# A change to a kernel

A Trainium2 kernel in raw Bass. Each change is traced through the code before it is run; then its result is given, and at the end why.

## The inputs

From the reference program:

~~~python
D_MODEL = 1024
BATCH = 1
SEQ = 512
DEPTH = 1
N_META = 16
EPS = 1e-6
D_FF = 2816
MLA_HEADS = 8
MLA_Q_RANK = 256
MLA_KV_RANK = 128
MLA_NOPE = 64
MLA_ROPE = 32
MLA_V = 64
ROPE_THETA = 10000.0
Q_BLOCK = 128
GDN_HEADS = 8
GDN_DK = 64
GDN_DV = 64
CONV_K = 4
CHUNK = 64
SPLITS = (MLA_Q_RANK, MLA_KV_RANK, MLA_ROPE,
          GDN_HEADS * GDN_DK, GDN_HEADS * GDN_DK, GDN_HEADS * GDN_DV,
          GDN_HEADS, GDN_HEADS, GDN_HEADS * GDN_DV,
          D_MODEL, D_MODEL)
D_IN = sum(SPLITS)
GDN_CONV_CH = 2 * GDN_HEADS * GDN_DK + GDN_HEADS * GDN_DV
HEAD_DIM = 64
D_MIX = D_MODEL
A_HEADS = D_MIX // 2 // HEAD_DIM
A_KV = A_HEADS // 4
B_HEADS = D_MIX // 2 // HEAD_DIM
B_KV = B_HEADS // 4
D_A = A_HEADS * HEAD_DIM
D_B = B_HEADS * HEAD_DIM
KV_A = A_KV * HEAD_DIM
KV_B = B_KV * HEAD_DIM
N_HEADS_TOTAL = A_HEADS + B_HEADS
SWA_WINDOW = 128
ATTN_BLOCK = 128
CMP_LEN = 32
CMP_STRIDE = 16
CMP_HIDDEN = 256
SEL_LEN = 64
SEL_TOPK = 16
NSA_WINDOW = 512
NSA_Q_CHUNK = 32
def setup_inputs(seed=0):
    out = dict(first_inputs(seed))
    for name, value in second_inputs(seed + 1).items():
        if name != "x":
            out[name + "_2"] = value
    return out
def setup_inputs(seed=0):
    import zlib
    import numpy as np
    out = dict(_drawn_inputs(seed))
    spreads = {}
    factors = {'ffn1_norm': 5.821,
     'mix_norm': 4.563,
     'q_norm': 8.0,
     'kv_norm': 8.0,
     'gdn_norm': 7.908,
     'ffn2_norm': 7.483,
     'final_norm': 2.902,
     'b_ada_2': 8.0,
     'norm_gain_2': 5.818,
     'b_nsa_gate_2': 8.0,
     'q_gain_a_2': 8.0,
     'k_gain_a_2': 8.0,
     'sinks_2': 49.783,
     'q_gain_b_2': 8.0,
     'k_gain_cmp_2': 8.0,
     'k_gain_sel_2': 8.0,
     'k_gain_win_2': 8.0,
     'cmp_pos_k_2': 8.0,
     'cmp_pos_v_2': 3.282,
     'w_cmp_k1_2': 5.766,
     'w_cmp_k2_2': 5.322,
     'rel_bias_2': 4.322}
    for name, (base, spread) in spreads.items():
        noise = np.random.default_rng([zlib.crc32(name.encode()), seed]).standard_normal(out[name].shape)
        drawn = base * np.exp(spread * noise) if base else spread * noise
        out[name] = __import__('jax').numpy.asarray(drawn.astype(out[name].dtype))
    for name, factor in factors.items():
        out[name] = (out[name] * factor).astype(out[name].dtype)
    return out
~~~

## The kernel

This version passes the check below. Parts that the changes do not touch are left out, as marked.

~~~python
import math
from contextlib import ExitStack
import numpy as np
import concourse.bass as bass
from concourse import mybir
P = 128
D_MODEL, SEQ, N_META, D_FF = 1024, 512, 16, 2816
EPS = 1e-6
KD = D_MODEL // P
T1 = N_META + SEQ
HT = T1 // 2
NH = 8
FJ = D_FF // P
FH = FJ // 2
QT = SEQ // P
CH = 64
NCH = (T1 + 48) // CH
PAD = NCH * CH - T1
NU = 4 * NCH
UB = 6
NB = NU // UB
# ... lines 22 to 25 left out
SLOT = 2048
# ... lines 27 to 49 left out
TABS = {}
# ... lines 51 to 55 left out
    TABS[_name] = _n
    _n += _c
NTAB = _n
GROUPS = 4 + 3 * QT
def build(nc, io):
    f32, f32r = mybir.dt.float32, mybir.dt.float32r
    ALU, ACT, AX = mybir.AluOpType, mybir.ActivationFunctionType, mybir.AxisListType
    ctx = ExitStack()
    def sem(name):
        return ctx.enter_context(nc.semaphore(name))
# ... lines 66 to 80 left out
    WHI_AT = top[0]
# ... lines 82 to 84 left out
    TAB = place("TAB", [P, NTAB])
# ... lines 86 to 107 left out
    RSTD, SQ, _ = region(a_u, ("RSTD", [P, T1], f32), ("SQ", [P, KD, T1], f32))
    _, _, GH, GL, TANH, SILU, GF, ADA, SILUC, JUNK, SILUT, _ = region(
# ... lines 110 to 113 left out
    GHS, GLS, _ = region(a_u + size([P, T1]) + size([P, 48]), ("GHS", [P, FH, SEQ], f32r), ("GLS", [P, FH, SEQ], f32r))
    REV = TAB[0:16, TABS["oh"]:TABS["oh"] + 383]
    NROW = NCH * CH
# ... lines 117 to 119 left out
    RQ, RK, _ = region(a_u + 8 * size([P, T1]) + size([P, 3, T1]), ("RQ", [P, T1], f32), ("RK", [P, T1], f32))
# ... lines 121 to 124 left out
    VM, PB1, PTS1, PTM, DSB1, OTF1, NM1, RS1, RI1, NMF1, a_at1 = region(
# ... lines 126 to 129 left out
    RW, GPA, a_rw = region(a_at1, ("RW", [P, 3, NROW], f32), ("GPA", [P, 5, NU], f32))
# ... lines 131 to 133 left out
    GSQ, _ = region(a_tr - size([P, 8, T1]), ("GSQ", [P, 8, T1], f32))
    TR, a_prc = region(a_tr, ("TR", [40, 4, NROW], f32))
    EU, _ = region(a_tr, ("EU", U3, f32))
    PRC, GPB, _ = region(a_prc, ("PRC", [P, 12, NROW], f32), ("GPB", [P, NU], f32))
    CT1 = TAB[:, TABS["cos"]:TABS["cos"] + 2 * T1].rearrange("p (a b) -> p a b", a=2)
    GB, IT, VB, SV, SE, a_se = region(
# ... lines 140 to 142 left out
    IX, QX, a_qx = region(WHI_AT + 4 * SLOT, ("IX", U3, f32), ("QX", U3, f32))
    assert a_qx <= WLO_AT + 4 * SEQ
    VTANH, _ = region(arena + 2 * size(U3), ("VTANH", [P, 4, T1], f32))
    KDEC, TTT, KBG, TB, UMB, AB, a_ab = region(
# ... lines 147 to 149 left out
    VN, _ = region(a_qk + 3 * size(U3), ("VN", [P, 2, 4, CH], f32))
    UL2, UH2, _ = region(a_prc + 12 * size([P, NROW]) - 2 * size([P, KD, SEQ]), ("UL2", [P, KD, SEQ], f32r),
                         ("UH2", [P, KD, SEQ], f32r))
    GOH, GOL, OSQ, OR, ZT, _ = region(
# ... lines 154 to 163 left out
    XP, _ = region(a_oc - size([P, QT, SEQ]), ("XP", [P, 2, 16, 64], f32))
    HTN, HCT, _ = region(a_oc, ("HTN", [P, 256], f32), ("HCT", [P, 256], f32))
    CPT, _ = region(a_oc, ("CPT", [NCMP, 2, NH, P], f32))
# ... lines 167 to 170 left out
    KSQ, KRS, _ = region(a_psq, ("KSQ", [P, 32], f32), ("KRS", [P, 32], f32))
    PSQ, PRS = (TAB[:, TABS[x]:TABS[x] + 2 * SEQ].rearrange("p (a b) -> p a b", a=2) for x in ("cos", "lvl"))
    CPB, _ = region(a_v, ("CPB", [P, 4 * NH, NCMP], f32))
    YH, YL, _ = region(arena, ("YH", [P, KD, SEQ], f32r), ("YL", [P, KD, SEQ], f32r))
# ... lines 175 to 177 left out
    OB, YF, _ = region(a_v, ("OB", [P, SEQ], f32), ("YF", [P, SEQ], f32))
    DSB = KEEP[:, 0:SEQ]
    PS = ctx.enter_context(nc.psum_tensor("PS", [P, 8, 512], f32))
# ... lines 181 to 189 left out
    def units(t, b):
        return t[:, b * UB:(b + 1) * UB, :]
    def over(ap, n):
        return ap.unsqueeze(1).to_broadcast([P, n, CH])
    def along(ap, n, w=CH):
        return ap.unsqueeze(2).to_broadcast([P, n, w])
# ... lines 196 to 201 left out
    def joined(bank):
        return PS[:, bank:bank + 2, :].rearrange("p a b -> p (a b)")[:, 512 - HT:512 - HT + T1]
    def psum(bank, w):
        return joined(bank) if w > 512 else PS[:, bank, 0:w]
    def first_half(t, i):
        return t[:, 0, :].rearrange("p (a b) -> p a b", a=2)[:, :, i * KD // 2 * P:(i + 1) * KD // 2 * P]
    def load_h(eng, i):
        ks = slice(i * KD // 2, (i + 1) * KD // 2)
# ... lines 210 to 233 left out
    pt_ps, pt_rdy, pv_done = sem("probs_t_in_psum"), sem("probs_t_ready"), sem("values_done")
    o_free, gn_rdy, gf_rdy = sem("o_psum_free"), sem("gate_normed"), sem("hidden_ready")
    ot_f, ot_hi, ot_lo, sink_e = sem("o_t_ready"), sem("o_t_hi"), sem("o_t_lo"), sem("sink_exp_ready")
    cv_m, cv_c, cv_t, cv_s = sem("conv_taps_added"), sem("conv_done"), sem("conv_tanh"), sem("conv_silu")
    l_sq, l_ss, l_r = sem("qk_conv_squared"), sem("qk_conv_summed"), sem("qk_conv_logs")
# ... lines 239 to 245 stand in the diff
        "masked_ready", "a_in_psum", "a_ready", "update_in_psum", "inverse_updated"))
    uw_ps, u_rdy, w_rdy = sem("uw_in_psum"), sem("u_ready"), sem("w_ready")
    st_rdy, ws_ps, vn_rdy, sa_ps, o_ps, o_ev = (sem(x) for x in (
        "state_ready", "ws_in_psum", "v_new_ready", "state_add_in_psum", "delta_o_in_psum",
# ... lines 250 to 260 left out
    kc_ps, kc_f, kc_sq, kc_ss, kc_r, kc_rdy = (sem(x) for x in (
        "cmp_kv_psum", "cmp_kv_copied", "cmp_k_squared", "cmp_k_summed", "cmp_k_rstd", "cmp_k_ready"))
    cs_ps, cs_z, cs_e, cs_p, ct_ps, ct_ev, co_ps, co_rdy = (sem(x) for x in (
        "cmp_scores", "cmp_shifted", "cmp_exp", "cmp_probs", "cmp_probs_t", "cmp_probs_t_ready",
# ... lines 265 to 272 stand in the diff
        "far_min_ready"))
    U0, I0, G0 = 4 * NH, 4 * QT, QT
    class Chain:
        def __init__(self, eng, s):
# ... lines 277 to 288 left out
        after = chunk_width(ORDER[at_ + 1], 0) if at_ + 1 < len(ORDER) else 0
# ... lines 290 to 345 left out
    LATENT = [dict(g=g, qi=QT - 1 - g, j=j, w=P * (QT - g), n=N_META + P * (QT - g), last=j == 3)
# ... lines 347 to 355 left out
    def _(sp):
# ... lines 357 to 361 left out
        sp.dma_start(TAB[:, 0:TABS["cos"]], io["tabs"][:, 0:TABS["cos"]]).then_inc(ones_ld, 16)
        def load(name):
            def body(n, j, turn, slot, nxt):
# ... lines 365 to 372 left out
                if isinstance(n, int) and n == 1:
                    sp.dma_start(RELB[:, :], io["rel"]).then_inc(tab_ld, 16)
                    sp.dma_start(TAB[:, TABS["cos"]:], io["tabs"][:, TABS["cos"]:]).then_inc(tab_ld, 16)
            return body
        def spread_rows():
            sp.wait_ge(gt_d, 6)
            sp.dma_start(io["rows"][0], RW[B8, 0, :]).then_inc(row_st, 16)
            sp.dma_start(io["rows"][1], RW[A8, 1, :]).then_inc(row_st, 16)
            sp.wait_ge(row_st, 32)
# ... lines 382 to 386 left out
                                 bass.AP(io["rows"].tensor, (NH * i + p) * NROW, [[0, CH], [2 * NROW, 4], [1, NROW]]))\
# ... lines 388 to 403 left out
    def _(pool):
# ... lines 405 to 417 left out
        G2, G1 = nc.gpsimd.tensor_tensor, nc.gpsimd.tensor_scalar
        pool.wait_ge(gp_ev, 1)
        pool.wait_ge(kx_ld, 32)
        G2(EU[:, :, :], EU[:, :, :], along(GPA[:, 0, :], NU), ALU.subtract).then_inc(px_d, 1)
        pool.wait_ge(px_d, 1)
        G1(EU[:, :, :], EU[:, :, :], 16.0, None, ALU.min).then_inc(px_d, 1)
        pool.wait_ge(qx_ld, 32)
        pool.wait_ge(kn_ps, 9)
        G2(IX[:, :, :], QX[:, :, :], along(GPA[:, 0, :], NU), ALU.subtract).then_inc(px_d, 1)
        pool.wait_ge(px_d, 3)
# ... lines 428 to 433 stand in the diff
        pool.dma_start(W2C[:, :, :, :], io["w2"]).then_inc(w1_ld, 16)
        pool.wait_ge(rev_st, 32)
        pool.wait_ge(hc_ps, 1)
        pool.dma_start(DT[:, :, :], bass.AP(io["rev"].tensor, 127, [[383, P], [P * 384, 16], [1, 256]]))\
# ... lines 438 to 441 left out
    def _(pe):
        mm = nc.tensor.matmul
        def mm3(out, slot, c, hi, lo, first, last, w=P):
# ... lines 445 to 463 left out
        def relative_rows():
            pe.wait_ge(tab_ld, 32)
            pe.wait_ge(evac, START["f1d0"] - 1)
            mm(PS[0:16, 6, 0:383], RELB[:, :], TAB[0:32, TABS["oh"]:TABS["oh"] + 383], start=True,
# ... lines 468 to 565 left out
        pe.sem_inc(mm_done, 1)
# ... lines 567 to 585 left out
        pe.sem_inc(mm_done, 1)
        def per_token():
            pe.wait_ge(gt_d, 6)
            pe.wait_ge(vm_rdy, 5)
# ... lines 590 to 593 left out
            for t in range(4):
                last = mm(PS[:, 6, P + NCH * t:P + NCH * (t + 1)],
                          TAB[R8, TABS["sel"] + t * P:TABS["sel"] + (t + 1) * P],
                          RW[R8, 2, CH - 1:NROW:CH], start=True, stop=True)
            last.then_inc(gp_ps, 1)
        def cvu(group, u, p):
            t, n = divmod(u, NCH)
            return PRC[CH * p:CH * (p + 1), 4 * group + t, n * CH:(n + 1) * CH]
        def qk_products(b):
            for r in range(UB):
                u = b * UB + r
# ... lines 605 to 616 stand in the diff
                if i < n:
                    x, s = LATENT[i], i % 2
                    if i == 0:
                        pe.wait_ge(vm_rdy, 4)
# ... lines 621 to 635 left out
                if 0 <= i - 2 < n:
                    x, s = LATENT[i - 2], i % 2
# ... lines 638 to 653 left out
                if 0 <= i - 3 < n:
# ... lines 655 to 659 left out
                    if x["j"] == 0 and x["g"]:
                        pe.wait_ge(o_free, x["g"])
# ... lines 662 to 671 left out
                    last.then_inc(pv_done, 1)
# ... lines 673 to 681 left out
        def pair_attention():
            n = len(PAIRS)
            for i in range(n + 3):
# ... lines 685 to 699 left out
                if 0 <= i - 2 < n:
                    x, s = PAIRS[i - 2], i % 2
                    for p in range(2):
                        pe.wait_ge(exp_rdy, U0 + 2 * (i - 2) + p + 1)
                        if i >= 3:
                            pe.wait_ge((pt_rdy, pc_rdy1)[p], I0 + i - 2)
# ... lines 706 to 719 left out
                if 0 <= i - 3 < n:
                    x, s = PAIRS[i - 3], (i - 3) % 2
                    pe.wait_ge(pt_rdy, I0 + i - 2)
                    pe.wait_ge(pc_rdy1, I0 + i - 2)
                    if x["j"] == 0 and x["group"]:
                        pe.wait_ge(o_free, G0 + x["group"])
                    tiles_ = x["w"] // P
                    for t in range(tiles_):
                        for p in range(2):
                            rows = slice(CH * p, CH * (p + 1))
# ... lines 730 to 732 left out
                    last.then_inc(pv_done, 1)
        pe.wait_ge(kr_rdy, NH)
        pe.wait_ge(k_act, NH)
        latent_attention()
        def un(t, u, p):
# ... lines 738 to 760 stand in the diff
                    i = SIDE * (LEVELS * g + lv) + x
                    pe.wait_ge(um_rdy, i + 1)
                    if lv == 0:
                        if g:
# ... lines 765 to 767 left out
                    for r in range(UB):
                        for p in range(2):
                            rows = slice(CH * p, CH * (p + 1))
                            last = mm(PS[rows, 2 * x, r * CH:(r + 1) * CH], UMB[rows, x, r, :],
                                      TAB[rows, TABS["i64"]:TABS["i64"] + CH] if lv == 0 else
                                      TB[rows, x, r, :], start=True, stop=True)
                    last.then_inc(a_ps, 1)
                for x in range(SIDE if lv else 0):
# ... lines 776 to 779 left out
                    for r in range(UB):
                        u = b * UB + r
                        for p in range(2):
                            rows = slice(CH * p, CH * (p + 1))
# ... lines 784 to 789 left out
            for x in range(SIDE):
                b = SIDE * g + x
                pe.wait_ge(t_rdy, SIDE * (LEVELS * (g + 1) - 1) + x + 1)
                pe.wait_ge(vb_rdy, b + 1)
                for r in range(UB):
                    u = b * UB + r
                    for p in range(2):
                        rows = slice(CH * p, CH * (p + 1))
                        mm(PS[rows, 2 * x, r * CH:(r + 1) * CH], un(TTT, u, p), un(VB, u, p),
# ... lines 799 to 802 left out
        pe.wait_ge(u_rdy, NB)
        pe.wait_ge(w_rdy, NB)
# ... lines 805 to 991 left out
        def last_product(n, j, turn, slot, nxt):
            pe.wait_ge(lo_rdy, n + 2)
            pe.wait_ge(evac, n - 1)
            for ks in (range(4), range(4, KD)):
                pe.wait_ge(ot_lo, G0 + 2 * QT - (1 if ks[0] == 0 else 0))
# ... lines 997 to 1003 left out
    def _(act):
        A = nc.scalar.activation
        chain = Chain(act, act_chain)
        def hi_part(n, slot, turn, w):
            if w:
# ... lines 1009 to 1011 left out
                A(WHI[:, slot, 0:w], RAW[:, slot, 0:w], ACT.Copy).then_inc(hi_rdy, 1)
        def next_hi(n, turn, slot, nxt):
            hi_part(n + 1, 1 - slot, turn + slot, nxt)
        def rstd(out, sums, d, scale=1.0, eps=0):
# ... lines 1016 to 1019 left out
        def row_factors(v):
            c0, w = NORMS[v]
            act.wait_ge(ss_done, TURN[v])
            if v == 0:
                r = RSTD[:, :].rearrange("p (b e n) -> p e b n", b=2, e=2)
                for e in range(2):
                    last = A(r[:, e, :, :], PS[:, e:4:2, e * HT:e * HT + T1 // 4], ACT.Ln, bias=CST[:, 0:1],
                             scale=1.0 / D_MODEL)
                chain(last)
                A(RSTD[:, :], RSTD[:, :], ACT.Exp, scale=-0.5).then_inc(rstd_rdy, 1)
# ... lines 1030 to 1035 left out
        def ffn(f, c0, w):
            for half in range(2):
                m0 = f * FJ + half * FH - START[f"f{f + 1}u{half}"]
                def up(n, j, turn, slot, nxt):
# ... lines 1040 to 1047 left out
                    A(TANH[:, slot, 0:w], SILU[:, slot, 0:w], ACT.Tanh, scale=0.5).then_inc(tanh_rdy, 1)
                    act.wait_ge(gf_rdy, q + 1)
                    A(hidden(f)[0][:, j, 0:w], GF[:, slot, 0:w], ACT.Copy).then_inc(gh_rdy, 1)
# ... lines 1051 to 1068 left out
        A(first_half(WHI, 0), first_half(RAW, 0), ACT.Copy).then_inc(hi_rdy, 1)
# ... lines 1070 to 1072 left out
        A(first_half(WHI, 1), first_half(RAW, 1), ACT.Copy).then_inc(hi_rdy, 1)
# ... lines 1074 to 1080 left out
        A(SILUT[:, :], SILUC[:, :], ACT.Tanh, scale=0.5).then_inc(ct_rdy, 1)
        ready_for_rstd()
        ffn(0, 0, T1)
        def conv_tanh(c):
            for t in (2 * c - 4, 2 * c - 3):
                act.wait_ge(cv_c, t + 1)
                if t >= 2:
                    act.wait_ge(cv_s, t - 1)
                A(CTT[:, t % 2, :], CT[:, t % 2, :], ACT.Tanh, scale=0.5).then_inc(cv_t, 1)
        def conv_squares(c):
            t = 2 * c - 4
            act.wait_ge(cv_s, t + 2)
            A(GSQ[:, t:t + 2, :], PRC[:, t:t + 2, PAD:], ACT.Square).then_inc(l_sq, 2)
        def latents(j):
# ... lines 1095 to 1098 left out
            if j == 4:
                act.wait_ge(gt_d, 1)
                A(TR[R8, 2:4, :], TR[R8, 2:4, :], ACT.Exp).then_inc(gt_a, 1)
                A(CST[R8, 2:3], COL[R8, COLS["alog"]:COLS["alog"] + 1], ACT.Exp).then_inc(gt_a, 1)
# ... lines 1103 to 1108 left out
            if j == 5:
                act.wait_ge(c_f, 1)
                A(CHI[:, :, :], CF[:, :, :], ACT.Copy).then_inc(c_hi, 1)
# ... lines 1112 to 1124 left out
        for h in range(NH):
            A(KH[CH:96, h, :], KROT[CH:96, 0, :], ACT.Copy).then_inc(kr_rdy, 1)
# ... lines 1127 to 1129 left out
        for i, rows in enumerate((R8, A8)):
            A(RW[R8, i, PAD:].rearrange("p (b n) -> p b n", b=2), PS[rows, 4:6, 0:HT], ACT.Ln,
              bias=CST[rows, 4 + i:5 + i], scale=64.0 if i == 0 else 1.0).then_inc(l_r, 1)
        chain(A(CST[:, 3:4], EPS_AP, ACT.Exp))
        scale = -float(96) ** -0.5
        for i, t in enumerate((2, 3, 0, 1)):
            act.wait_ge(uq_ps, 4 + i + 1)
            for p in range(2):
                A(QH[0:CH, 2 * t + p, :], PS[CH * p:CH * (p + 1), 4 + t, 0:SEQ], ACT.Copy,
                  scale=scale).then_inc(q_act, 1)
        for i, t in enumerate((0, 1, 3, 2)):
            act.wait_ge(kn_ps, i + 1)
# ... lines 1142 to 1147 stand in the diff
                if 0 <= i - 2 < n:
                    w, s = LATENT[i - 2]["w"], i % 2
                    act.wait_ge(pt_ps, 2 * (i - 2) + 1)
                    if i >= 4:
                        act.wait_ge(pv_done, i - 3)
                    A(PTS1[:, s, 0, 0:w], PS[:, 4, 0:w], ACT.Copy)
                    act.wait_ge(pt_ps, 2 * (i - 2) + 2)
                    A(PTM[:, s, :, :], PS[0:N_META, 7, 0:2 * P].rearrange("m (p q) -> m p q", p=2), ACT.Copy)\
                        .then_inc(pt_rdy, 1)
                if i < n:
                    x, s = LATENT[i], i % 2
                    for p in range(2):
                        c = 2 * i + p
# ... lines 1161 to 1166 stand in the diff
                    if g:
                        act.wait_ge(o_free, g)
                    A(DSB1[:, :], PS[:, 7, :], ACT.Copy).then_inc(den_rdy, 1)
                if i == 6:
                    act.wait_ge(gt_d, 8)
                    A(GPB[:, :], GPA[:, 3, :], ACT.Exp).then_inc(gp_x, 1)
                    A(GPA[:, 1:3, :], GPA[:, 1:3, :], ACT.Exp).then_inc(gp_x, 1)
                    A(GPA[:, 4, :], GPA[:, 4, :], ACT.Exp).then_inc(gp_x, 1)
# ... lines 1175 to 1184 stand in the diff
                    A(OTH[:, 0:4, P * qi:P * (qi + 1)], OTF1[:, :].rearrange("p (f q) -> p f q", f=4),
                      ACT.Copy).then_inc(ot_hi, 1)
        def pair_attention():
            n = len(PAIRS)
            ys = 0
            for i in range(n + 5):
                if 0 <= i - 2 < n:
                    w = PAIRS[i - 2]["w"]
                    act.wait_ge(pt_ps, U0 + 2 * (i - 2) + 1)
                    if i >= 4:
                        act.wait_ge(pv_done, I0 + i - 3)
                    A(PTS2[:, i % 2, 0, 0:w], PS[:, 4, 0:w], ACT.Copy).then_inc(pt_rdy, 1)
                if 0 <= i - 2 < n and PAIRS[i - 2]["last"]:
                    g = PAIRS[i - 2]["group"]
                    act.wait_ge(den_ps, G0 + g + 1)
                    if g:
                        act.wait_ge(o_free, G0 + g)
                    A(DSB, PS[:, 7, :], ACT.Copy).then_inc(den_rdy, 1)
                if i < n:
                    x, s = PAIRS[i], i % 2
                    for p in range(2):
# ... lines 1206 to 1209 left out
                        A(PB2[:, s, p, 0:x["w"]], PS[:, 2 - 2 * s + p, 0:x["w"]], ACT.Exp, bias=NM2[:, c:c + 1],
                          scale=-1.0, accum_out=RS2[:, c:c + 1]).then_inc(exp_rdy, 1)
                    if x["last"] and x["kind"] == "A":
                        act.wait_ge(sink_s, x["qi"] + 1)
                        A(SNK[:, 8:16], SNK[:, 0:8], ACT.Exp).then_inc(sink_e, 1)
                if 0 <= i - 4 < n and PAIRS[i - 4]["last"] and PAIRS[i - 4]["kind"] != "sel":
                    x = PAIRS[i - 4]
                    ys += 1
                    f = 0 if x["kind"] == "A" else 4
                    act.wait_ge(ot_f, G0 + ys)
# ... lines 1220 to 1227 stand in the diff
        for g in range(NB // SIDE):
            for lv in range(1, LEVELS):
                for x in range(SIDE):
                    act.wait_ge(a_ps, SIDE * (LEVELS * g + lv) + x + 1)
                    if lv > 1 or g:
                        act.wait_ge(d_ps, SIDE * ((LEVELS - 1) * g + lv - 2) + x + 1)
                    A(AB[:, x, :, :], PS[:, 2 * x, 0:UB * CH].rearrange("p (r c) -> p r c", c=CH),
                      ACT.Copy).then_inc(ab_rdy, 1)
                k = (LEVELS - 1) * g + lv - 1
                if k < KD:
                    if k == 0:
                        act.wait_ge(vt_ps, NB)
                    high(2, k)
            for x in range(SIDE):
                b = SIDE * g + x
                act.wait_ge(uw_ps, b + 1)
                A(units(KBG, b), PS[:, 2 * x + 1, 0:UB * CH].rearrange("p (r c) -> p r c", c=CH),
                  ACT.Copy).then_inc(w_rdy, 1)
        for n in range(NCH):
            act.wait_ge(o_ps, n + 1)
            A(chunk_of(TTT, n), PS[:, 2 + n % 2, 0:4 * CH].rearrange("p (t c) -> p t c", c=CH),
              ACT.Copy).then_inc(o_ev, 1)
        act.wait_ge(o_ev, NCH)
        A(OSQ[:, :, :], pair_rows(TTT)[:, :, PAD + N_META:], ACT.Square).then_inc(osq_rdy, 1)
        def z_tanh(c):
            act.wait_ge(evac, START["z"] + c + 1)
            A(OSQ[:, 2 * c:2 * c + 2, :], ZT[:, 2 * c:2 * c + 2, :], ACT.Tanh, scale=0.5).then_inc(zt_rdy, 1)
        def delta_high(c):
            act.wait_ge(gof_rdy, c + 1)
            A(GOH[:, 2 * c:2 * c + 2, :], OR[:, 2 * c:2 * c + 2, :], ACT.Copy).then_inc(goh_rdy, 1)
        stream(act, "z", only_weights, straight=True)
        act.wait_ge(oss_ps, 1)
        for t, b in ((0, 2), (2, 6)):
            last = A(OR[:, t:t + 2, :], PS[:, b:b + 2, 0:SEQ], ACT.Ln, bias=CST[:, 0:1], scale=1.0 / CH)
        chain(last)
        A(OR[:, :, :], OR[:, :, :], ACT.Exp, scale=-0.5).then_inc(or_rdy, 1)
# ... lines 1264 to 1266 left out
        def merge(n, j, turn, slot, nxt):
# ... lines 1268 to 1271 left out
            if slot == 1:
                act.wait_ge(evac, n)
                A(TG[:, :, :], TG[:, :, :], ACT.Tanh, scale=0.5).then_inc(tg_rdy, 1)
                act.wait_ge(mf_rdy, d1)
                k = d1 - 1
                A(MH[:, k, :], MF[:, 1, :], ACT.Copy).then_inc(mh_rdy, 1)
# ... lines 1278 to 1306 left out
        def gate_tanh(c):
# ... lines 1308 to 1313 left out
            A((PRS if c % 2 else PSQ)[:, a:a + w, :], P2[:, 2 * c + a:2 * c + a + w, :], ACT.Tanh, scale=0.5).then_inc(z_t, 1)
# ... lines 1315 to 1321 left out
        def compress_tanh():
            act.wait_ge(hc_ps, 1)
            A(HTN[:, :], PS[:, 6, 0:256], ACT.Tanh, scale=0.5).then_inc(hc_t, 1)
# ... lines 1325 to 1329 left out
        def compressed_exp():
            act.wait_ge(cs_z, 1)
            A(CPB[:, :, :], CPB[:, :, :], ACT.Exp).then_inc(cs_e, 1)
        def compressed_probs(qi):
# ... lines 1334 to 1336 left out
            A(CPT[:, qi % 2, :, :].rearrange("p (a h) q -> p a (h q)", a=2), PS[0:NCMP, 6:8, 0:512],
              ACT.Copy).then_inc(ct_ev, 1)
        def compressed_copy(qi):
            act.wait_ge(co_ps, qi + 1)
            A(OC[:, qi, :], PS[:, 2 + qi % 2, :], ACT.Copy).then_inc(co_rdy, 1)
        def into_heads(n, j, turn, slot, nxt):
            next_hi(n, turn, slot, nxt)
            if j == 0:
                act.wait_ge(bg_d, 1)
                A(GATE[:, :, :], GATE[:, :, :], ACT.Tanh, scale=0.5).then_inc(bg_a, 1)
# ... lines 1347 to 1379 left out
    def _(dve):
        V = nc.vector
        chain = Chain(dve, dve_chain)
        TT, STT, TS = V.tensor_tensor, V.scalar_tensor_tensor, V.tensor_scalar
# ... lines 1384 to 1523 left out
        def conv_tap(t, d, y):
            x, w, e = PRC[:, t, PAD:], col("conv", 4 * t + d), 3 - d
            if d == 3:
                if t >= 2:
                    dve.wait_ge(cv_s, t - 1)
                TS(y, x, w, None, ALU.mult).then_inc(cv_m, 1)
            else:
                dve.wait_ge(cv_m, 3 * (t - t % 2) + 2 * e + t % 2 - 1)
                STT(y[:, e:T1], x[:, 0:T1 - e], w, y[:, e:T1], ALU.mult, ALU.add)\
                    .then_inc(cv_m if d else cv_c, 1)
# ... lines 1534 to 1538 left out
        def value_taps(i):
            for t0, i0 in ((8, 6), (10, 10)):
                if i0 <= i < i0 + 4:
                    d = i - i0
                    for t in (t0, t0 + 1):
                        y, w = CT1[:, t - t0, :], col("conv", 4 * t + d)
                        x = PRC[:, t, PAD - 3 + d:PAD - 3 + d + T1]
                        if d == 0:
                            if t >= 10:
                                dve.wait_ge(cv_c, t - 1)
                            TS(y, x, w, None, ALU.mult).then_inc(cv_m, 1)
                        else:
                            dve.wait_ge(cv_m, 3 * (t - t % 2) + 2 * d + t % 2 - 1)
                            STT(y if d < 3 else x, x, w, y, ALU.mult, ALU.add).then_inc(cv_m if d < 3 else cv_c, 1)
        def conv_silu(c):
            for t in (2 * c - 4, 2 * c - 3):
                dve.wait_ge(cv_t, t + 1)
                dve.wait_ge(cv_c, t + 1)
                STT(PRC[:, t, PAD:], CTT[:, t % 2, :], 1.0, CT[:, t % 2, :], ALU.add, ALU.mult)\
                    .then_inc(cv_s, 1)
        def gate_inputs():
            dve.wait_ge(evac, START["w1"] + 2)
            V.memset(TR[R8, 0:2, 0:PAD], 0.0).then_inc(dve_chain, 1)
# ... lines 1562 to 1567 left out
        def gate_logs():
            dve.wait_ge(gt_a, 3)
            chain(STT(TR[R8, 0:2, :], TR[R8, 0:2, :], 0.0, TR[R8, 2:4, :], ALU.max, ALU.add))
            V.memset(TR[R8, 2, 0:PAD], 0.0).then_inc(dve_chain, 1)
            V.memset(TR[R8, 3, :], 1.0).then_inc(dve_chain, 1)
            chain.n += 2
            TS(TR[R8, 2, PAD:], TR[R8, 0, PAD:], CST[R8, 2:3], -1.0, ALU.mult, ALU.mult).then_inc(gt_d, 1)
# ... lines 1575 to 1581 left out
        def gate_exponents():
            dve.wait_ge(gt_d, 5)
            dve.wait_ge(l_r, 2)
            STT(RW[A8, 1, :], RW[R8, 0, :], -0.5, RW[R8, 2, :], ALU.mult, ALU.add).then_inc(dve_chain, 1)
# ... lines 1586 to 1589 left out
            STT(RW[R8, 0, :], RW[R8, 1, :], 0.5, RW[R8, 2, :], ALU.mult, ALU.add).then_inc(gt_d, 1)
        def gate_columns():
# ... lines 1592 to 1598 left out
            V.tensor_copy(GPA[:, 3, :], PS[:, 6, P:P + NU]).then_inc(gp_ev, 1)
            dve.wait_ge(gp_ev, 2)
            TS(GPA[:, 1, :], GPA[:, 1, :], -1.0, -math.log(2.0), ALU.mult, ALU.add).then_inc(gt_d, 1)
            TT(GPA[:, 4, :], GPA[:, 3, :], GPA[:, 0, :], ALU.subtract).then_inc(gt_d, 1)
# ... lines 1603 to 1643 left out
        scale = -float(96) ** -0.5
        cos, sin = tab("cos", 0, T1), tab("sin", 0, T1)
        dve.wait_ge(cv_s, 8)
        dve.wait_ge(uq_ps, 4)
        for r in range(2):
            STT(ROT[:, r, :], PS[:, r, 0:SEQ], scale, cos[:, N_META:T1], ALU.mult, ALU.mult)
            last = STT(ROT[:, 2 + r, :], PS[:, 2 + r, 0:SEQ], scale, sin[:, N_META:T1], ALU.mult, ALU.mult)
        last.then_inc(rot_rdy, 1)
        dve.wait_ge(rot_rdy, 1)
        for h in range(NH):
            rows = slice(32 * (h % 4), 32 * (h % 4) + 32)
# ... lines 1655 to 1658 left out
        dve.sem_inc(evac, 1)
        dve.wait_ge(kr_rdy, NH)
        dve.wait_ge(kn_ps, 5)
        V.tensor_copy(VM[0:N_META, 0, :], PS[0:N_META, 0, 0:SEQ]).then_inc(vm_rdy, 1)
        for t in range(1, 5):
            dve.wait_ge(kn_ps, 5 + t)
# ... lines 1665 to 1670 stand in the diff
                if i < n:
                    x, s = LATENT[i], i % 2
# ... lines 1673 to 1680 stand in the diff
                        V.tensor_tensor_reduce(z, z, tab("mB", P, 2 * P), 1.0, NMF1[:, c:c + 1], ALU.add, ALU.min,
                                               NM1[:, c:c + 1]).then_inc(max_rdy, 1)
                if 0 <= i - 1 < n and LATENT[i - 1]["last"]:
                    g = LATENT[i - 1]["g"]
# ... lines 1685 to 1689 left out
                if 0 <= i - 2 < n:
                    w = LATENT[i - 2]["w"]
                    dve.wait_ge(pt_ps, 2 * (i - 2) + 2)
                    if i >= 4:
                        dve.wait_ge(pv_done, i - 3)
                    V.tensor_copy(PTS1[:, i % 2, 1, 0:w], PS[:, 5, 0:w]).then_inc(pc_rdy1, 1)
                value_taps(i)
                if 0 <= i - 5 < n and LATENT[i - 5]["last"]:
                    qi = LATENT[i - 5]["qi"]
                    sl = slice(P * qi, P * (qi + 1))
# ... lines 1700 to 1705 stand in the diff
                    dve.wait_ge(den_rdy, g + 1)
                    TT(OTF1[:, :], PS[:, 6, :], DSB1[:, :], ALU.mult).then_inc(o_free, 1)
                    dve.wait_ge(o_free, g + 1)
                    dve.sem_inc(ot_f, 1)
        def pair_attention():
            n = len(PAIRS)
            fars = ys = 0
            def tiles4(ap):
                return ap.rearrange("p (f q) -> p f q", f=4)
            for i in range(n + 6):
                if i < n:
                    x, s = PAIRS[i], i % 2
                    w, near = x["w"], x["near"]
                    dve.wait_ge(s_ps, I0 + i + 1)
                    if w > near:
# ... lines 1721 to 1727 stand in the diff
                        z = PS[:, 2 - 2 * s + p, w - near:w]
                        first = NSINK[:, h:h + 1] if x["kind"] == "A" else NMF[:, p, fars - 1:fars] if w > near else 3.0e38
                        bias = DT[:, (h if x["kind"] == "A" else 8 + h), 2 * P - near:2 * P]
                        V.tensor_tensor_reduce(z, z, bias, 1.0, first, ALU.add, ALU.min, NM2[:, c:c + 1])\
# ... lines 1732 to 1756 left out
                if 0 <= i - 2 < n:
                    w = PAIRS[i - 2]["w"]
                    dve.wait_ge(pt_ps, U0 + 2 * (i - 2) + 2)
                    if i >= 4:
                        dve.wait_ge(pv_done, I0 + i - 3)
                    V.tensor_copy(PTS2[:, i % 2, 1, 0:w], PS[:, 5, 0:w]).then_inc(pc_rdy1, 1)
                if 0 <= i - 5 < n and PAIRS[i - 5]["last"] and PAIRS[i - 5]["kind"] != "sel":
                    x = PAIRS[i - 5]
                    f = 0 if x["kind"] == "A" else 4
                    sl = slice(P * x["qi"], P * (x["qi"] + 1))
# ... lines 1767 to 1769 left out
                if 0 <= i - 3 < n and PAIRS[i - 3]["last"]:
                    x = PAIRS[i - 3]
                    g, qi = x["group"], x["qi"]
                    dve.wait_ge(pv_done, I0 + i - 2)
                    dve.wait_ge(den_rdy, G0 + g + 1)
                    if x["kind"] == "win":
                        TT(YF[:, :], PS[:, 6, :], DSB, ALU.mult).then_inc(o_free, 1)
                        dve.wait_ge(o_free, G0 + g + 1)
                        TT(OB[:, :], OB[:, :], YF[:, :], ALU.add).then_inc(ob_rdy, 1)
                    else:
                        TT(OB[:, :], PS[:, 6, :], DSB, ALU.mult).then_inc(o_free, 1)
                        dve.wait_ge(o_free, G0 + g + 1)
# ... lines 1782 to 1784 left out
                    else:
                        if x["kind"] == "win":
                            dve.wait_ge(ob_rdy, 2 * qi + 2)
                        ys += 1
                        f0 = 13 if x["kind"] == "A" else 17
# ... lines 1790 to 1818 stand in the diff
        for g in range(NB // SIDE):
            def mask_level(lv, x):
                if lv:
                    dve.wait_ge(a_ps, SIDE * (LEVELS * g + lv - 1) + x + 1)
                TT(UMB[:, x, :, :], units(EU, SIDE * g + x),
                   LVL[:, lv:lv + 1, :].to_broadcast([P, UB, CH]), ALU.mult).then_inc(um_rdy, 1)
            for x in range(SIDE):
                mask_level(0, x)
            for x in range(SIDE):
                i = SIDE * LEVELS * g + x
                dve.wait_ge(um_rdy, i + 1)
                V.tensor_tensor(units(TTT, SIDE * g + x), identity, UMB[:, x, :, :], ALU.subtract)
                dve.wait_ge(a_ps, i + 1)
                TT(TB[:, x, :, :], identity, PS[:, 2 * x, 0:UB * CH].rearrange("p (r c) -> p r c", c=CH),
# ... lines 1833 to 1835 left out
            for lv in range(1, LEVELS):
# ... lines 1837 to 1839 left out
                if g == 0 and lv < LEVELS - 1:
                    dve.wait_ge(gq_rdy, 1)
                    TT(pair_rows(GB)[:, lv - 1, :], PRC[:, lv - 1, :], pair_rows(GB)[:, lv - 1, :], ALU.mult)
                for x in range(SIDE):
# ... lines 1844 to 1846 left out
                    def bank(k):
                        return PS[:, 2 * x + k, 0:UB * CH].rearrange("p (r c) -> p r c", c=CH)
                    if lv < LEVELS - 1:
                        TT(TB[:, x, :, :], TB[:, x, :, :], bank(0), ALU.subtract)
                    TT(units(TTT, b), units(TTT, b), bank(1), ALU.subtract).then_inc(t_rdy, 1)
# ... lines 1852 to 1859 left out
        dve.sem_inc(st_rdy, 1)
        for n in range(NCH):
# ... lines 1862 to 1869 left out
            TT(VN[:, n % 2, :, :], chunk_of(VB, n), ws, ALU.subtract).then_inc(vn_rdy, 1)
# ... lines 1871 to 1886 left out
        def delta_gated(c):
# ... lines 1888 to 1890 left out
            STT(OR[:, sl, :], OR[:, sl, :], 0.5, ZT[:, sl, :], ALU.mult, ALU.mult).then_inc(gof_rdy, 1)
# ... lines 1892 to 1905 left out
        def merge(n, j, turn, slot, nxt):
# ... lines 1907 to 1918 left out
            STT(MF[:, 1, :], TG[:, 1, :], 1.0, PS[:, 5, 0:SEQ], ALU.add, ALU.mult).then_inc(evac, 1)
# ... lines 1920 to 1924 left out
        dve.sem_inc(ml_rdy, 1)
        stream(dve, "mg", merge, first=2)
        def outward(n, j, turn, slot, nxt):
# ... lines 1928 to 1930 left out
            STT(h, PS[:, 4 * slot:4 * slot + 2, 0:SEQ], 0.5, h, ALU.mult, ALU.add).then_inc(evac, 1)
# ... lines 1932 to 1947 left out
        for k in range(KD):
            STT(SQ[:, k, tokens], H[:, k, tokens], col("ng2", k), RSTD[:, tokens], ALU.mult, ALU.mult).then_inc(uf_rdy, 1)
# ... lines 1950 to 2226 left out
    io["rows"] = nc.dram_tensor("rows", [2, NH, NCH * CH], mybir.dt.float32).ap()
# ... lines 2228 to 2239 left out
~~~

## The check

Each version is built for the chip and then run in the instruction-level simulator with its race detector on. The run must end, and the outputs must be finite and agree with the reference within bounds. A version can fail by a data race, a semaphore race, a deadlock, NaN or inf, wrong values, a read of memory that it has not written, or a refusal by the build. The simulator fills memory that was never written with NaN and refuses most reads of bytes that still belong to an earlier tile.

## Change 1, to the kernel above

~~~diff
--- before.py
+++ after.py
@@ -239,7 +239,7 @@
     gt_a, gt_d = sem("gate_scalar_steps"), sem("gate_vector_steps")
     gq_rdy = sem("q_decays_ready")
     eu_a, it_a, vt_ps, vb_rdy = (sem(x) for x in (
-        "k_decays_ready", "qk_decays_ready", "v_t_in_psum", "v_units_ready"))
+        "k_exponentials_ready", "qk_exponentials_ready", "v_t_in_psum", "v_units_ready"))
     gp_ps, gp_ev, gp_x = sem("per_token_in_psum"), sem("per_token_read"), sem("per_token_exp")
     pr_ps, pr_rdy = sem("products_in_psum"), sem("products_ready")
     um_rdy, a_ps, ab_rdy, d_ps, t_rdy = (sem(x) for x in (
@@ -265,8 +265,8 @@
         "cmp_o_psum", "cmp_o_ready"))
     out_st, cs_n = sem("out_stored"), sem("cmp_probs_scaled")
     sink_s, se_rdy = sem("sink_shifted"), sem("state_decayed")
-    vm_rdy, fm_rdy, row_st, kx_ld, qx_ld, px_d = (sem(x) for x in (
-        "value_tile_copied", "latent_far_min_ready", "gate_rows_stored", "k_rows_spread",
+    vm_rdy, kd_rdy, row_st, kx_ld, qx_ld, px_d = (sem(x) for x in (
+        "value_tile_copied", "decayed_keys_ready", "gate_rows_stored", "k_rows_spread",
         "q_rows_spread", "exponents_shifted"))
     pc_rdy1, ri_rdy, den_ps, den_rdy, ob_rdy, far_rdy = (sem(x) for x in (
         "pair_probs_copied_1", "factors_ready", "factors_t_psum", "factors_t_ready", "branch_sum_ready",
@@ -428,6 +428,10 @@
         G1(IX[:, :, :], IX[:, :, :], 16.0, None, ALU.min).then_inc(px_d, 1)
         pool.wait_ge(px_d, 4)
         G2(IX[:, :, :], IX[:, :, :], over(tab("mlater", 0, CH), NU), ALU.add).then_inc(px_d, 1)
+        pool.wait_ge(cv_t, 12)
+        G2(VTANH[:, :, :], VTANH[:, :, :], PRC[:, 8:12, PAD:], ALU.mult).then_inc(px_d, 1)
+        pool.wait_ge(px_d, 6)
+        G2(PRC[:, 8:12, PAD:], PRC[:, 8:12, PAD:], VTANH[:, :, :], ALU.add).then_inc(cv_s, 4)
         pool.wait_ge(ss_done, TURN[5])
         pool.dma_start(W1V[:, :, :], io["w1v"]).then_inc(w1_ld, 16)
         pool.dma_start(W1K[:, :, :], io["w1k"]).then_inc(w1_ld, 16)
@@ -605,12 +609,22 @@
                 for p in range(2):
                     rows = slice(CH * p, CH * (p + 1))
                     def bank(i):
-                        return PS[rows, 4 * (b % 2) + i, r * CH:(r + 1) * CH]
+                        return PS[rows, 3 * (b % 2) + i, r * CH:(r + 1) * CH]
                     i64 = TAB[rows, TABS["i64"]:TABS["i64"] + CH]
                     mm(bank(0), cvu(1, u, p), cvu(1, u, p), start=True, stop=True)
                     mm(bank(1), cvu(1, u, p), cvu(0, u, p), start=True, stop=True)
                     last = mm(bank(2), cvu(1, u, p), i64, start=True, stop=True)
             last.then_inc(pr_ps, 1)
+        def v_transposes(b):
+            if b >= 2:
+                pe.wait_ge(vb_rdy, b - 1)
+            for r in range(UB):
+                u = b * UB + r
+                for p in range(2):
+                    rows = slice(CH * p, CH * (p + 1))
+                    last = mm(PS[rows, 6 + b % 2, r * CH:(r + 1) * CH], cvu(2, u, p),
+                              TAB[rows, TABS["i64"]:TABS["i64"] + CH], start=True, stop=True)
+            last.then_inc(vt_ps, 1)
         def latent_attention():
             n = len(LATENT)
             for i in range(n + 3):
@@ -738,23 +752,21 @@
             return t[CH * p:CH * (p + 1), u, :]
         pe.wait_ge(pt_rdy, len(LATENT))
         pe.wait_ge(pc_rdy1, len(LATENT))
-        pe.wait_ge(o_free, QT)
         for b in range(1, NB):
             if b >= 2:
-                pe.wait_ge(pr_rdy, b - 1)
+                pe.wait_ge(pr_rdy, 2 * (b - 1))
+                pe.wait_ge(kd_rdy, b - 1)
             qk_products(b)
-        pe.wait_ge(cv_s, 12)
-        for b in range(NB):
-            if b >= 2:
-                pe.wait_ge(vb_rdy, b - 1)
-            for r in range(UB):
-                u = b * UB + r
-                for p in range(2):
-                    rows = slice(CH * p, CH * (p + 1))
-                    last = mm(PS[rows, 3 + 4 * (b % 2), r * CH:(r + 1) * CH], cvu(2, u, p),
-                              TAB[rows, TABS["i64"]:TABS["i64"] + CH], start=True, stop=True)
-            last.then_inc(vt_ps, 1)
-        pe.wait_ge(pr_rdy, NB)
+            if b == NB - 2:
+                pe.wait_ge(cv_s, 12)
+                pe.wait_ge(o_free, QT)
+                for v in range(2):
+                    v_transposes(v)
+        for b in range(2, NB):
+            v_transposes(b)
+        pe.wait_ge(pr_rdy, 2 * NB)
+        pe.wait_ge(kd_rdy, NB)
+        pe.wait_ge(vb_rdy, NB)
         for g in range(NB // SIDE):
             for lv in range(LEVELS):
                 for x in range(SIDE):
@@ -1142,6 +1154,12 @@
             for p in range(2):
                 A(halves(KH[0:CH, 2 * t + p, :]), PS[CH * p:CH * (p + 1), 2 * t:2 * t + 2, 0:HT],
                   ACT.Copy).then_inc(k_act, 1)
+        def decayed_keys(b):
+            act.wait_ge(pr_rdy, 2 * b + 1)
+            for r in range(UB):
+                u = b * UB + r
+                last = A(KDEC[:, u, :], PS[:, 3 * (b % 2) + 2, r * CH:(r + 1) * CH], ACT.Copy, scale=GPA[:, 4, u:u + 1])
+            last.then_inc(kd_rdy, 1)
         def latent_attention():
             n = len(LATENT)
             for i in range(n + 4):
@@ -1161,6 +1179,9 @@
                         act.wait_ge(max_rdy, c + 1)
                         A(PB1[:, s, p, 0:x["n"]], scores(i, p, 0, x["n"]), ACT.Exp, bias=NM1[:, c:c + 1],
                           scale=-1.0, accum_out=RS1[:, c:c + 1]).then_inc(exp_rdy, 1)
+                if i == n + 1:
+                    act.wait_ge(cv_c, 12)
+                    A(VTANH[:, :, :], PRC[:, 8:12, PAD:], ACT.Tanh, scale=0.5).then_inc(cv_t, 4)
                 if 0 <= i - 2 < n and LATENT[i - 2]["last"]:
                     g = LATENT[i - 2]["g"]
                     act.wait_ge(den_ps, g + 1)
@@ -1175,10 +1196,9 @@
                 if i == 13:
                     act.wait_ge(px_d, 2)
                     A(EU[:, :, :], EU[:, :, :], ACT.Exp).then_inc(eu_a, 1)
-                if i == n + 1:
+                if i == 14:
                     act.wait_ge(px_d, 5)
-                    for b in range(NB):
-                        A(units(IT, b), units(IX, b), ACT.Exp).then_inc(it_a, 1)
+                    A(IX[:, :, :], IX[:, :, :], ACT.Exp).then_inc(it_a, 1)
                 if 0 <= i - 4 < n and LATENT[i - 4]["last"]:
                     qi = LATENT[i - 4]["qi"]
                     act.wait_ge(ot_f, LATENT[i - 4]["g"] + 1)
@@ -1220,8 +1240,8 @@
                     A(YH[:, f:f + 4, P * x["qi"]:P * (x["qi"] + 1)],
                       YF[:, :].rearrange("p (f q) -> p f q", f=4), ACT.Copy).then_inc(ot_hi, 1)
         latent_attention()
-        act.wait_ge(cv_c, 12)
-        A(VTANH[:, :, :], PRC[:, 8:12, PAD:], ACT.Tanh, scale=0.5).then_inc(cv_t, 4)
+        for b in range(NB):
+            decayed_keys(b)
         A(GB[:, :, :], QX[:, :, :], ACT.Exp).then_inc(gq_rdy, 1)
         n = START["z"]
         hi_part(n, n % 2, n // 2, WIDTH["z"])
@@ -1665,6 +1685,23 @@
             V.tensor_copy(VM[:, t, :], PS[:, (0, 1, 2, 3, 6)[t], 0:SEQ]).then_inc(vm_rdy, 1)
         dve.wait_ge(vm_rdy, 5)
         dve.sem_inc(evac, 1)
+        def delta_products(b):
+            if b == 0:
+                dve.wait_ge(gp_x, 3)
+                dve.wait_ge(eu_a, 1)
+                dve.wait_ge(it_a, 1)
+            dve.wait_ge(pr_ps, b + 1)
+            def bank(i):
+                return PS[:, 3 * (b % 2) + i, 0:UB * CH].rearrange("p (r c) -> p r c", c=CH)
+            if b == 0:
+                dve.wait_ge(pv_done, len(LATENT))
+            TT(units(KBG, b), bank(2), along(GPA[:, 2, b * UB:(b + 1) * UB], UB), ALU.mult).then_inc(pr_rdy, 1)
+            TT(units(EU, b), bank(0), units(EU, b), ALU.mult)
+            TT(units(IT, b), bank(1), units(IX, b), ALU.mult).then_inc(pr_rdy, 1)
+        def values_by_beta(b):
+            dve.wait_ge(vt_ps, b + 1)
+            TT(units(VB, b), PS[:, 6 + b % 2, 0:UB * CH].rearrange("p (r c) -> p r c", c=CH),
+               along(GPA[:, 1, b * UB:(b + 1) * UB], UB), ALU.mult).then_inc(vb_rdy, 1)
         def latent_attention():
             n = len(LATENT)
             for i in range(n + 6):
@@ -1673,8 +1710,8 @@
                     w = x["n"]
                     both = PS[:, 0:4:2, 0:w - P] if w > SEQ else PS[:, 2 * s:2 * s + 2, 0:w - P]
                     dve.wait_ge(s_ps, i + 1)
-                    V.tensor_reduce(NMF1[:, 2 * i:2 * i + 2], both, AX.X, ALU.min).then_inc(fm_rdy, 1)
-                    dve.wait_ge(fm_rdy, i + 1)
+                    V.tensor_reduce(NMF1[:, 2 * i:2 * i + 2], both, AX.X, ALU.min).then_inc(far_rdy, 1)
+                    dve.wait_ge(far_rdy, i + 1)
                     for p in range(2):
                         c = 2 * i + p
                         z = scores(i, p, w - P, w)
@@ -1700,6 +1737,8 @@
                     dve.wait_ge(ot_hi, LATENT[i - 5]["g"] + 1)
                     TT(OTL[:, 0:4, sl], OTF1[:, :].rearrange("p (f q) -> p f q", f=4),
                        OTH[:, 0:4, sl].bitcast(f32), ALU.subtract).then_inc(ot_lo, 1)
+                if i >= n + 2 and i < n + 4:
+                    delta_products(i - n - 2)
                 if 0 <= i - 3 < n and LATENT[i - 3]["last"]:
                     g = LATENT[i - 3]["g"]
                     dve.wait_ge(pv_done, i - 2)
@@ -1721,7 +1760,7 @@
                         V.tensor_reduce(NMF[:, :, fars], PS[:, 2 - 2 * s:4 - 2 * s, 0:w - near], AX.X, ALU.min)\
                             .then_inc(far_rdy, 1)
                         fars += 1
-                        dve.wait_ge(far_rdy, fars)
+                        dve.wait_ge(far_rdy, I0 + fars)
                     for p in range(2):
                         h = x["j"] + 4 * p
                         c = NH * x["group"] + 2 * x["j"] + p
@@ -1790,29 +1829,13 @@
                         STT(tiles4(YF[:, :]), tiles4(OB[:, :]), 0.5, P2[:, f0:f0 + 4, P * qi:P * (qi + 1)], ALU.mult,
                             ALU.mult).then_inc(ot_f, 1)
         latent_attention()
-        dve.wait_ge(gp_x, 3)
-        for b in range(NB):
-            dve.wait_ge(pr_ps, b + 1)
-            dve.wait_ge(eu_a, 1)
-            dve.wait_ge(it_a, b + 1)
-            def bank(i):
-                return PS[:, 4 * (b % 2) + i, 0:UB * CH].rearrange("p (r c) -> p r c", c=CH)
-            def value(i):
-                return along(GPA[:, i, b * UB:(b + 1) * UB], UB)
-            TT(units(EU, b), bank(0), units(EU, b), ALU.mult)
-            TT(units(IT, b), bank(1), units(IT, b), ALU.mult)
-            TT(units(KBG, b), bank(2), value(2), ALU.mult)
-            chain(TT(units(KDEC, b), bank(2), value(4), ALU.mult))
-            dve.sem_inc(pr_rdy, 1)
-            if b == 1:
-                dve.wait_ge(cv_t, 12)
-                STT(PRC[:, 8:12, PAD:], VTANH[:, :, :], 1.0, PRC[:, 8:12, PAD:], ALU.add, ALU.mult)\
-                    .then_inc(cv_s, 4)
-        dve.wait_ge(cv_s, 12)
-        for b in range(NB):
-            dve.wait_ge(vt_ps, b + 1)
-            TT(units(VB, b), PS[:, 3 + 4 * (b % 2), 0:UB * CH].rearrange("p (r c) -> p r c", c=CH),
-               along(GPA[:, 1, b * UB:(b + 1) * UB], UB), ALU.mult).then_inc(vb_rdy, 1)
+        for b in range(2, NB - 1):
+            delta_products(b)
+        for b in range(2):
+            values_by_beta(b)
+        delta_products(NB - 1)
+        for b in range(2, NB):
+            values_by_beta(b)
         LVL = TAB[:, TABS["lvl"]:TABS["lvl"] + LEVELS * CH].rearrange("p (l c) -> p l c", c=CH)
         dve.wait_ge(vb_rdy, NB)
         identity = over(tab("i64", 0, CH), UB)
~~~

### Trace

1. The diff, in order.
- Names: `eu_a`/`it_a` strings change; `fm_rdy` becomes `kd_rdy`, six targets for six strings.
- Pool: two operations on `VTANH` and `PRC[:, 8:12]`, raising `px_d` and `cv_s`.
- PE: `qk_products` uses banks 3*(b%2)+i; `v_transposes` uses banks 6+b%2; the waits on `pr_rdy`, `kd_rdy`, `cv_s`, `o_free` are rearranged.
- ACT: `decayed_keys` writes KDEC; VTANH moves to i==17; the IX exp moves to i==14, in place, raising `it_a` once.
- DVE: `delta_products` and `values_by_beta`; the first two products go into the latent loop; `far_rdy` replaces `fm_rdy`, with an I0 offset later.

2. Constants. T1=528, NCH=9, PAD=48, NU=36, UB=6, NB=6, len(LATENT)=16, I0=16. Each unit block is 6*64=384 fp32, inside a 512-element bank.

3. Names and `far_rdy`. Could the pair waits pass early? Every latent trip runs `tensor_reduce(...).then_inc(far_rdy, 1)`, 16 in all, even at the last group (n=144, 16 far columns). The pair loop waits for 16+fars after its fars-th increment: 17 first. Both increments and waits are on DVE. Closed.

4. Pool. `px_d` stands at 5 after the mask add. Pool waits `cv_t` 12, which ACT reaches at i==17 after `cv_c` 12. DVE raises `cv_c` to 12 in `value_taps(13)`, so DVE does not depend on Pool there. The product takes `px_d` to 6, and Pool waits for 6 before the add reads VTANH. The Trainium skill's warning about Q7 cores is met by that wait. The result x*tanh + x equals the old (tanh+1)*x. All operands are SBUF fp32, legal for Pool.

5. Does `cv_s` have racing incrementers? DVE made the first 8, and `dve.wait_ge(cv_s, 8)` precedes the value taps. Pool's +4 follows `cv_c` 12 through `cv_t`, so it is ordered after those 8. The wait for 12 can be met only with Pool's part.

6. VTANH written earlier. It lies at arena+18432, 8448 bytes. What might still be read there? At i=17 ACT has first waited `pt_ps` 31 and 32, transposes of item 15, issued after all score matmuls; PE completes in program order per the skill. Score operands there would be dead. Value products 14 and 15 may still run; the base lines of VM and the probability buffers are left out. Other regions (YH/YL of 32768 bytes at arena, `a_v` used separately) are consistent with VM lying above, but do not prove it. VTANH readers finish before VB can overwrite it: values wait `vt_ps`, which follows `cv_s` 12.

7. PE banks by hand. b=0 uses 0,1,2 as before (its call is left out). b=1 uses 3,4,5: bank 3's last scores were consumed before item 15 was transposed; 4 and 5 are released by `pt_rdy` 16 and `pc_rdy1` 16. Bank 6 is no longer used here, so dropping `o_free` before b=1 is covered. b=2 needs `pr_rdy` 2, `kd_rdy` 1; b=4 needs 6 and 3; b=5 needs 8 and 4. Each matches the complete readers of b-2.

8. Value banks. After products(4), PE waits `cv_s` 12 and `o_free` 4, then writes 6 and 7. DVE's fourth `o_free` follows the bank 6 read and `den_rdy` 4, ACT's read of bank 7. The PTM read of bank 7 is covered by `pt_rdy` 16. v=2 waits `vb_rdy` 1, v=5 waits `vb_rdy` 4. Correct counts.

9. ACT/DVE collision in bank 2 or 5? DVE reads bank(2) first into KBG and raises `pr_rdy` to 2b+1. ACT waits for exactly that and reads bank(2) while DVE reads bank(0) and bank(1). At b+1 DVE is in the other three banks; at b+2 PE had to see `kd_rdy` b+1. No pair meets in a bank.

10. Deadlock search. DVE at i=18 enters `delta_products(0)` before its `o_free` block. It needs `gp_x` 3 (ACT i=6), `eu_a` (ACT i=13), `it_a` (ACT i=14), `pr_ps` 1 and `pv_done` 16. PE's last value product needs `pt_rdy` 16 and `pc_rdy1` 16, both from i=17; `o_free` is asked only at j==0. DVE then gives `ot_f` 4, ACT leaves i=19 and runs `decayed_keys(0)`. PE b=2 waits for that. DVE order 2,3,4, values 0,1, product 5, values 2..5 matches PE order. No cycle.

11. ACT stalled at i=14 on `px_d` 5? Pool needs `qx_ld` 32 and `kn_ps` 9. The kn products precede latent attention on PE; the QX load's own waits are left out. Nothing printed makes them depend on ACT i≥14.

12. Operands. `scale=GPA[:, 4, u:u+1]` is a [P,1] pointer, which the skill allows for ACTIVATE; whether Copy has an extra builder limit it does not say. GPA[:,4] is ordered through DVE's `gp_x` 3 and `pr_rdy` 1. The PSUM reads are fp32 by DVE and ACT, with one PSUM input each.

13. KBG over live latent buffers? KBG(0) follows `pv_done` 16, so probabilities and values are dead, but DSB1 and OTF1 are still used at i=18 to 20. If KDEC starts at VM, KBG ends at 27648 while VM, PB1, PTS1 and PTM (10240+8448+8192+2048) put DSB1 at 28928. Those shapes are partly unprinted; no overlap is shown. KDEC(0) also follows `pv_done` through `pr_rdy`.

14. IX now lives until IT(5). ACT's `hi_part(n, n%2, ...)` for z follows `decayed_keys(5)`, which waits only `pr_rdy` 11, while the IX(5) read is covered by 12. IX begins at WHI_AT+8192, apparently slot 1, and IX(5) starts 7680 bytes further. Is z slot 1? Pool waits `kn_ps` 9 before writing IX, suggesting kn held slot 1 and z takes slot 0. START["z"] is left out. This is the least settled point, with no overlap proved.

15. Tail. PE waits `pr_rdy` 12, `kd_rdy` 6, `vb_rdy` 6: totals 2*6, 6, 6. EU, IT writes carry later increments on the same strict FIFO engine, and DVE waits `vb_rdy` 6 before using EU.

16. Weighing. No certain fault is found; the riskiest new access is DVE's late IX(5) read beside the z high part, apparently separated by the slot. The aliasing of VTANH at i=17 comes next, closed for score operands by `pt_ps` 32. The forecast is a pass, with the hidden layout as the remaining risk.

Verdict before the run: it passes the check (chance of passing: 74 in 100).

### Result

The version passed the check. It also gave the right result on a Trainium2 chip.

## Why change 1 passed

A near version failed with a data race:

~~~text
RaceCondition: Single-core race (core 0)
WRITE(KBG_122) without proper synchronization with prior op READ(PTS1_95) which is PE instruction #4381, but this WRITE is only synchronized with PE instructions through #4380.
Prior Instruction I-3843 :  PE Matmult wait:S[pair_probs_copied_1]>=15 out=[dt.float32@PS_set+3328:[[4096, 64], [1, 128]]] in=[dt.float32@PTS1_95_set:[[2048, 128], [1, 128]], dt.float32@VM_93_set+640:[[2560, 128], [1, 64]]] start_tensor_calc=True stop_tensor_calc=False tile_size=(128, 64) tile_position=(0, 0) 
[cut]
~~~

From that version to this one:

~~~diff
--- before.py
+++ after.py
@@ -755,5 +755,5 @@
         for b in range(1, NB):
             if b >= 2:
-                pe.wait_ge(pr_rdy, b - 1)
+                pe.wait_ge(pr_rdy, 2 * (b - 1))
                 pe.wait_ge(kd_rdy, b - 1)
             qk_products(b)
@@ -765,5 +765,5 @@
         for b in range(2, NB):
             v_transposes(b)
-        pe.wait_ge(pr_rdy, NB)
+        pe.wait_ge(pr_rdy, 2 * NB)
         pe.wait_ge(kd_rdy, NB)
         pe.wait_ge(vb_rdy, NB)
@@ -1156,5 +1156,5 @@
                   ACT.Copy).then_inc(k_act, 1)
         def decayed_keys(b):
-            act.wait_ge(pr_ps, b + 1)
+            act.wait_ge(pr_rdy, 2 * b + 1)
             for r in range(UB):
                 u = b * UB + r
@@ -1183,5 +1183,4 @@
                     act.wait_ge(cv_c, 12)
                     A(VTANH[:, :, :], PRC[:, 8:12, PAD:], ACT.Tanh, scale=0.5).then_inc(cv_t, 4)
-                    decayed_keys(0)
                 if 0 <= i - 2 < n and LATENT[i - 2]["last"]:
                     g = LATENT[i - 2]["g"]
@@ -1242,5 +1241,5 @@
                       YF[:, :].rearrange("p (f q) -> p f q", f=4), ACT.Copy).then_inc(ot_hi, 1)
         latent_attention()
-        for b in range(1, NB):
+        for b in range(NB):
             decayed_keys(b)
         A(GB[:, :, :], QX[:, :, :], ACT.Exp).then_inc(gq_rdy, 1)
@@ -1695,7 +1694,9 @@
             def bank(i):
                 return PS[:, 3 * (b % 2) + i, 0:UB * CH].rearrange("p (r c) -> p r c", c=CH)
+            if b == 0:
+                dve.wait_ge(pv_done, len(LATENT))
+            TT(units(KBG, b), bank(2), along(GPA[:, 2, b * UB:(b + 1) * UB], UB), ALU.mult).then_inc(pr_rdy, 1)
             TT(units(EU, b), bank(0), units(EU, b), ALU.mult)
-            TT(units(IT, b), bank(1), units(IX, b), ALU.mult)
-            TT(units(KBG, b), bank(2), along(GPA[:, 2, b * UB:(b + 1) * UB], UB), ALU.mult).then_inc(pr_rdy, 1)
+            TT(units(IT, b), bank(1), units(IX, b), ALU.mult).then_inc(pr_rdy, 1)
         def values_by_beta(b):
             dve.wait_ge(vt_ps, b + 1)
~~~

The riskiest place is DVE's first product at i=18, moved inside the latent loop. `delta_products(0)` writes KBG, and the message shows that KBG shares bytes with PTS1. PE's value products may still be reading PTS1 then. By that point DVE has waited for `pv_done` only up to 14, in the copy at i=17. The `pv_done` 16 wait stands after the call, in the `LATENT[i - 3]["last"]` block.

The near version's KBG write had no wait for `pv_done` 16 before it, only the wait for 14 at i=17. The message pairs WRITE(KBG_122) with the PE read of PTS1_95 by a Matmult waiting `S[pair_probs_copied_1]>=15`. That is item 14's product, since PE at i=17 waits for i-2=15, and DVE was synchronized only through #4380.

This version adds `dve.wait_ge(pv_done, len(LATENT))` under `if b == 0`, which is 16, ahead of the KBG write. The write therefore follows all sixteen value products. In the kernel before the change, the products ran after `latent_attention()`, whose i=18 block had already waited for 16.

The deciding rule comes from the message and the code: a write into aliased bytes must be ordered after their last reader, directly or through another engine's count, here by the wait for `pv_done` 16. `pr_ps` 1 did not supply that order.

The trace in hindsight. The forecast was right. Step 13 decided it: KBG(0) follows `pv_done` 16, and KDEC(0) follows it through `pr_rdy` 1. Step 16 ranked the IX(5) read first, although the near run broke at KBG.

Steps 6, 13 and 14 rested on region bases, shapes or START["z"] that are left out, step 7 on the left-out `qk_products(0)` call, and step 11 on the left-out waits of the QX load. The message confirms that KBG and PTS1 overlap. The pass settles for the simulator that VTANH at i=17, the slot guess for IX and the Copy with a pointer scale raise no failure. On the chip only the right result is shown; which of these orders would fail without its wait was not run there.

To carry over. When work is moved earlier into a loop and writes a buffer that reuses bytes of that loop, compare the semaphore count already waited for at the new position with the count raised by the last reader of those bytes.
